# A change to a kernel

A Trainium2 kernel in raw Bass. Each change is traced through the code before it is run; then its result is given, and at the end why.

## The inputs

From the reference program:

~~~python
D_MODEL = 1024
BATCH = 1
SEQ = 2048
DEPTH = 1
DEC_BATCH = 8
DEC_SEQ = 4
PAST_LEN = 2048
PAGE_SIZE = 128
PLE_DIM = 256
N_HEADS_SB = 8
HEAD_DIM_SB = 64
D_SB = N_HEADS_SB * HEAD_DIM_SB
N_GROUPS_MLP = 8
GROUP_DIM_MLP = 64
D_MLP = N_GROUPS_MLP * GROUP_DIM_MLP
D_MIX = D_SB + D_MLP
D_IN = 3 * D_SB + 2 * D_MLP
CHUNK = 128
Q_BLOCK = 128
D_FF = 2816
CONV_W = 3
EPS = 1e-6
SB_BIAS_INIT = -7.0
kernel_name = "hymba_stickbreak_chunkmlp_convffn_ple_step"
_drawn_inputs = setup_inputs
def setup_inputs(seed: int = 0) -> dict:
    key = jax.random.key(seed)
    ks = jax.random.split(key, 28)
    f32 = jnp.float32
    nrm = lambda k, shape, scale: jax.random.normal(k, shape, f32) * scale
    n_pages = PAST_LEN // PAGE_SIZE
    n_used = DEC_BATCH * n_pages
    n_phys = n_used + n_used // 4
    page_table = jax.random.permutation(ks[0], n_phys)[:n_used].reshape(DEC_BATCH, n_pages).astype(jnp.int32)
    return {
        "x_prompt": nrm(ks[1], (BATCH, SEQ, D_MODEL), 1.0),
        "x_sample": nrm(ks[2], (DEC_BATCH, DEC_SEQ, D_MODEL), 1.0),
        "cache_k": nrm(ks[3], (DEPTH, n_phys, PAGE_SIZE, N_HEADS_SB, HEAD_DIM_SB), 1.0),
        "cache_v": nrm(ks[4], (DEPTH, n_phys, PAGE_SIZE, N_HEADS_SB, HEAD_DIM_SB), 1.0),
        "state_conv": nrm(ks[5], (DEPTH, DEC_BATCH, CONV_W - 1, D_FF), 1.0),
        "page_table": page_table,
        "p_prompt": nrm(ks[6], (DEPTH, BATCH, SEQ, PLE_DIM), 1.0),
        "p_sample": nrm(ks[7], (DEPTH, DEC_BATCH, DEC_SEQ, PLE_DIM), 1.0),
        "norm_mix_g": 1.0 + nrm(ks[8], (DEPTH, D_MODEL), 0.1),
        "w_in": nrm(ks[9], (DEPTH, D_MODEL, D_IN), D_MODEL ** -0.5),
        "sb_bias": SB_BIAS_INIT + nrm(ks[24], (DEPTH, N_HEADS_SB), 0.5),
        "gn_sb": 1.0 + nrm(ks[10], (DEPTH, D_SB), 0.1),
        "gn_mlp": 1.0 + nrm(ks[11], (DEPTH, D_MLP), 0.1),
        "w_spatial": nrm(ks[12], (DEPTH, N_GROUPS_MLP, CHUNK, CHUNK), CHUNK ** -0.5),
        "b_spatial": 1.0 + nrm(ks[13], (DEPTH, N_GROUPS_MLP, CHUNK), 0.1),
        "w_out": nrm(ks[14], (DEPTH, D_MIX, D_MODEL), D_MIX ** -0.5),
        "norm_ffn_g": 1.0 + nrm(ks[15], (DEPTH, D_MODEL), 0.1),
        "w_up": nrm(ks[16], (DEPTH, D_MODEL, 2 * D_FF), D_MODEL ** -0.5),
        "conv_w": nrm(ks[17], (DEPTH, CONV_W, D_FF), CONV_W ** -0.5),
        "conv_b": nrm(ks[18], (DEPTH, D_FF), 0.02),
        "w_down": nrm(ks[19], (DEPTH, D_FF, D_MODEL), D_FF ** -0.5),
        "norm_ple_g": 1.0 + nrm(ks[20], (DEPTH, D_MODEL), 0.1),
        "w_ple_gate": nrm(ks[21], (DEPTH, D_MODEL, D_MODEL), D_MODEL ** -0.5),
        "w_ple_proj": nrm(ks[22], (DEPTH, PLE_DIM, D_MODEL), PLE_DIM ** -0.5),
        "final_norm_g": 1.0 + nrm(ks[23], (D_MODEL,), 0.1),
    }
def setup_inputs(seed=0):
    import zlib
    import numpy as np
    out = dict(_drawn_inputs(seed))
    spreads = {}
    factors = {'conv_b': 7.062, 'norm_ple_g': 4.627}
    for name, (base, spread) in spreads.items():
        noise = np.random.default_rng([zlib.crc32(name.encode()), seed]).standard_normal(out[name].shape)
        drawn = base * np.exp(spread * noise) if base else spread * noise
        out[name] = __import__('jax').numpy.asarray(drawn.astype(out[name].dtype))
    for name, factor in factors.items():
        out[name] = (out[name] * factor).astype(out[name].dtype)
    return out
~~~

## The kernel

This version passes the check below. Parts that the changes do not touch are left out, as marked.

~~~python
from contextlib import ExitStack
import concourse.bass as bass
from concourse import mybir
F32 = mybir.dt.float32
F32R = mybir.dt.float32r
I32 = mybir.dt.int32
ALU = mybir.AluOpType
ACT = mybir.ActivationFunctionType
AX = mybir.AxisListType
P = 128
BANK = 512
EPS = 1e-6
CHUNK_COLS = 512
class Alloc:
    def __init__(self, nc, ctx, phase):
        self.nc, self.ctx, self.phase, self.sems = nc, ctx, phase, []
    def sb(self, name, shape, dt=F32):
        return self.ctx.enter_context(self.nc.sbuf_tensor(f"{self.phase}_{name}", shape, dt))
    def bank(self, name, shape=(P, BANK)):
        return self.ctx.enter_context(self.nc.psum_tensor(f"{self.phase}_{name}", list(shape), F32))
    def sem(self, name):
        self.sems.append(self.nc.alloc_semaphore(name=f"{self.phase}_{name}"))
        return self.sems[-1]
# ... lines 24 to 74 left out
                nc.tensor.transpose(ps[:, 0:P], rows[:, :], keep["ident"][:, :]).then_inc(turned, 1)
# ... lines 76 to 79 left out
G_MIX, G_OUT, G_FFN, G_PLE, G_FIN, CONV_W0, CONV_B0 = 0, 8, 16, 24, 32, 40, 106
def project_mlp(nc, keep, T, D):
    NT = 17
    with ExitStack() as ctx:
# ... lines 84 to 90 left out
        x_hi = [m.sb(f"x_hi{n}", [P, 8, P], F32R) for n in range(2)]
        x_lo = [m.sb(f"x_lo{n}", [P, 8, P], F32R) for n in range(2)]
# ... lines 93 to 125 left out
        sq_done, rms_done, xT_ready, vm_ready, u_ready, v_ready, osq_done = (
# ... lines 127 to 149 left out
        def load_half(eng, n):
            c, half = divmod(n, 2)
# ... lines 152 to 159 left out
        with nc.Block() as block:
# ... lines 161 to 224 left out
                        last = nc.tensor.transpose(ps_x[:, k * P:(k + 1) * P], x_raw[s][:, k * P:(k + 1) * P], keep["ident"][:, :])
# ... lines 226 to 228 left out
                        last = nc.tensor.transpose(ps_p[:, k * P:(k + 1) * P], p_raw[s][:, k * P:(k + 1) * P], keep["ident"][:, :])
# ... lines 230 to 274 left out
                            last = nc.tensor.transpose((ps_mix, ps_o)[half][:, g * P:(g + 1) * P], ws[:, 4 * half + g, :], keep["ident"][:, :])
                        last.then_inc(s_turned, 1)
                    nc.tensor.transpose(ps_p[:, 2 * P:2 * P + 8], bs_raw[:, :], keep["ident"][0:8, 0:8]).then_inc(s_turned, 1)
# ... lines 278 to 349 left out
            def _(dve):
                def mean_square(t, s):
                    dve.wait_ge(sq_done, 2 * t + 2)
                    nc.vector.tensor_tensor(x_ms[s][:, :], x_sq[s][:, 0:1], x_sq[s][:, 1:2], ALU.add).then_inc(ms_done, 1)
# ... lines 354 to 356 left out
                    nc.vector.tensor_scalar(keep["rs"][:, bass.ds(t, 1)], x_rs[s][:, :], 1.0, None, ALU.mult)
# ... lines 358 to 421 left out
def project_qk(nc, keep, T, D):
    with ExitStack() as ctx:
# ... lines 424 to 428 left out
        x_hi = [m.sb(f"x_hi{n}", [P, 8, P], F32R) for n in range(2)]
        x_lo = [m.sb(f"x_lo{n}", [P, 8, P], F32R) for n in range(2)]
# ... lines 431 to 437 left out
        w_hi_done, w_lo_done, rs_done, hi_ready, lo_ready, k_proj, q_proj, k_ready, q_ready, k_turned, q_turned, kT_ready, qT_ready = (
# ... lines 439 to 443 left out
        KT, QT = (D[n].rearrange("(k p) t -> p k t", p=P) for n in ("KT", "QT"))
# ... lines 445 to 448 left out
        with nc.Block() as block:
            @block.sync
            def _(sp):
                def load(at, s):
                    sp.dma_start(xT[s][:, :, :], XT[:, :, bass.ds(at, P)]).then_inc(x_loaded[s], 16)
                def store(count, at, s, which):
                    ready, src, dst, stored = (kT_ready, kT, KT, kT_stored) if which == "k" else (qT_ready, qT, QT, qT_stored)
# ... lines 456 to 459 left out
                for n in range(4):
                    c, half = n // 2, n % 2
# ... lines 462 to 491 left out
                        last = nc.tensor.transpose(out[:, kt * P:(kt + 1) * P], src[:, kt * P:(kt + 1) * P], keep["ident"][:, :])
# ... lines 493 to 546 left out
            def _(dve):
                def prepare(n, s, loads, rs_at):
# ... lines 549 to 552 left out
                    rs = keep["rs"][:, bass.ds(rs_at, 1)]
# ... lines 554 to 557 left out
                def turned(n, s, which, stores):
                    signal, ready, src, dst, stored, own = (
# ... lines 560 to 597 left out
def attend(nc, keep, T, D, join):
    HEADS, NQ, LAG = 8, 16, 3
    STEPS = HEADS * NQ
# ... lines 601 to 614 left out
    groups = [1 + s % NQ // 4 for s in range(STEPS)]
# ... lines 616 to 670 left out
    with ExitStack() as ctx:
# ... lines 672 to 678 left out
        bias, minus_bias = ([m.sb(f"{n}{s}", [P, 1]) for s in range(2)] for n in ("bias", "minus_bias"))
        oT = [m.sb(f"oT{s}", [64, BANK]) for s in range(2)]
        far, warm = m.sb("far", [P, P]), m.sb("warm", [P, 1])
# ... lines 682 to 695 left out
        ps_t = [m.bank(f"ps_t{s}") for s in range(3)]
# ... lines 697 to 699 left out
        o_ready, o_out, made, cast, rest_zeroed = (m.sem(n) for n in ("o_ready", "o_out", "made", "cast", "rest_zeroed"))
# ... lines 701 to 737 left out
        with nc.Block() as block:
# ... lines 739 to 812 left out
            def _(pe):
# ... lines 814 to 842 left out
                def turn(s, r):
                    bank = claim(("turn", s, r))
                    for kt in range(4 * r, min(4 * r + 4, s % NQ + 1)):
                        last = nc.tensor.transpose(bank[:, kt % 4 * P:kt % 4 * P + P], rest[s % 4][:, kt * P:(kt + 1) * P], keep["ident"][:, :])
# ... lines 847 to 860 left out
                def sample_keys(g, k, bi):
                    n = page_slot(g, 0, k, bi)
                    pe.wait_ge(page_loaded[n], 16 * page_loads(g, 0, k, bi))
                    bank = claim(("key", g, k, bi))
                    for hp in range(4):
                        last = nc.tensor.transpose(bank[:, hp * P:(hp + 1) * P], slots[n][:, hp * P:(hp + 1) * P], keep["ident"][:, :])
                    last.then_inc(filled, 1)
                def sample_logits(g, pair):
# ... lines 869 to 871 left out
                    bank = claim(("z", g, pair))
# ... lines 873 to 877 left out
                def sample_new(g):
                    bank = claim(("new", g))
# ... lines 880 to 884 left out
                def sample_turn(g, r):
                    pe.wait_ge(weighted, 2 * g + 1)
                    bank = claim(("turn_s", g, r))
                    for kt in range(4):
                        last = nc.tensor.transpose(bank[:, kt * P:(kt + 1) * P], beta_s[:, (4 * r + kt) * P:(4 * r + kt + 1) * P], keep["ident"][:, :])
                    last.then_inc(filled, 1)
                def sample_turn_new(g):
                    pe.wait_ge(weighted, 2 * g + 2)
                    bank = claim(("turn_new", g))
                    nc.tensor.transpose(bank[0:4 * PB, 0:P], a_new[:, :], keep["ident"][:, :]).then_inc(filled, 1)
                def sample_sum(g, k):
# ... lines 896 to 900 left out
                    bank = claim(("sum", g, k))
# ... lines 902 to 909 left out
                def sample_mix(g):
                    pe.wait_ge(owned, g + 1)
                    bank = claim(("mix", g))
# ... lines 913 to 953 left out
            def _(act):
# ... lines 955 to 960 left out
                def sigmoid(t, g):
# ... lines 962 to 967 left out
                    nc.scalar.activation(rest[t % 4][:, c0:c0 + w - skip], ps_z[at % 2][:, skip:w], ACT.Sigmoid, scale=-1.0,
                                         bias=minus_bias[t // NQ % 2][:, :]).then_inc(b_done, 1)
# ... lines 970 to 977 left out
                def sample_sigmoids(g, u):
                    if u < KEY_UNITS and u % 4 == 3:
# ... lines 980 to 982 left out
                        nc.scalar.activation(beta_s[:, 2 * P * (u // 4):2 * P * (u // 4 + 1)], bank_of(key)[:, 0:2 * P], ACT.Sigmoid,
                                             bias=row_bias[:, :]).then_inc(emptied_by(key), 1)
# ... lines 985 to 1046 left out
            def _(dve):
# ... lines 1048 to 1073 left out
                def product(s):
                    r = rest[s % 4][:, 0:keys_of(s) - 1][:, ::-1]
                    dve.wait_ge(b_done, granule(s, granules[s] - 1) + 3)
                    nc.vector.tensor_tensor_scan(r, r, r, 1.0, ALU.mult, ALU.min).then_inc(product_done, 1)
# ... lines 1078 to 1081 left out
                def sample_masks():
                    ident = keep["ident"]
# ... lines 1084 to 1090 left out
                    for q in range(3):
                        done = nc.vector.tensor_reduce(earlier[:, q:q + 1], row_query[:, q + 1:4], AX.X, ALU.add)
# ... lines 1093 to 1118 left out
                def sample_sums(g, u):
                    if U_SUM <= u < U_MIX:
# ... lines 1121 to 1127 left out
                        if u == U_MIX - 1:
                            dve.wait_ge(summed, n + 1)
                            nc.vector.tensor_tensor(own[:, :].rearrange("p (h d) -> p h d", h=8), own[:, :].rearrange("p (h d) -> p h d", h=8),
                                                    row_head[:, :].unsqueeze(2).to_broadcast([P, 8, 64]), ALU.mult).then_inc(owned, 1)
# ... lines 1132 to 1141 left out
                nc.vector.tensor_copy(ident_b[:, :], keep["ident"][:, :]).then_inc(cast, 1)
                dve.wait_ge(made, 2)
                nc.vector.tensor_copy(far_b[:, :], far[:, :]).then_inc(cast, 1)
                first_operands()
                for t in range(STEPS + LAG + 2):
# ... lines 1147 to 1150 left out
                    if has(t - 1):
                        product(t - 1)
# ... lines 1153 to 1157 left out
                    for half in range(2):
                        part, h = t % NQ - PART_AT[half], t // NQ + 1 - half
                        if 0 <= part < 3 and h < HEADS:
                            operands(2 * h + half, part)
def finish_tokens(nc, keep, T, D, join):
    NB, TB, NJ = 5, 416, 22
    SLABS, UNITS = 88, 76
    O_AT, U_AT, D_AT, P_AT = 0, 8, 52, 76
# ... lines 1166 to 1177 stand in the diff
        raw = join["raw"]
        w_hi = [m.sb(f"w_hi{n}", [P, 1024], F32R) for n in range(4)]
        w_lo = [m.sb(f"w_lo{n}", [P, 1024], F32R) for n in range(4)]
        p_raw = m.sb("p_raw", [P, 2, TB])
        rs_sb = m.sb("rs_sb", [P, TB])
        ssum, sq, rs = (m.sb(n, [P, TB]) for n in ("ssum", "sq", "rs"))
        gate = m.sb("gate", [P, TB + 2])
# ... lines 1185 to 1196 stand in the diff
        raw_loaded, mix_loaded = join["raw_loaded"], join["mix_loaded"]
        hi_split, lo_split, slab_done, acc_free = (m.sem(n) for n in ("hi_split", "lo_split", "slab_done", "acc_free"))
        h_loaded, p_loaded, st_loaded, st_turned, st_ready, carry_zero = (
            m.sem(n) for n in ("h_loaded", "p_loaded", "st_loaded", "st_turned", "st_ready", "carry_zero"))
        mix_scaled, mix_hi, mix_lo = (m.sem(n) for n in ("mix_scaled", "mix_hi", "mix_lo"))
        mix_sq, mix_added, mix_sum, mix_rms, mix_rs = (m.sem(n) for n in ("mix_sq", "mix_added", "mix_sum", "mix_rms", "mix_rs"))
        sq_done, s_added, xhi_done, xlo_done, sum_ready, rms_done, rs_done = (
# ... lines 1204 to 1211 stand in the diff
            T[n][0].rearrange("(k p) n -> p k n", p=P) for n in ("w_out", "w_up", "w_down", "w_ple_gate", "w_ple_proj"))
        XT, PT, MIXT = (D[n].rearrange("(k p) t -> p k t", p=P) for n in ("XT", "PT", "MIXT"))
        def col(n, count=1):
            return keep["cols"][:, bass.ds(n, count)]
        STEPS, STEPS_LAST = 5, 11
        with nc.Block() as block:
            @block.sync
            def _(sp):
# ... lines 1220 to 1227 left out
                def out_loads(b):
                    q4 = b * (SLABS // 4)
                    for k in range(4 if isinstance(b, int) else 0, 8):
                        slab(q4, O_AT + k, w_out[:, :, k * P:(k + 1) * P])
                def other_loads(b):
                    q4 = b * (SLABS // 4)
                    with sp.Fori(0, NJ // 2) as jj:
                        for e in range(2):
                            for part in range(2):
                                n = sp.snap(part * NJ * P + (2 * jj + e) * P)
                                slab(q4 + jj, U_AT + 2 * e + part, w_up[:, :, bass.ds(n, P)])
                    for mt in range(8):
                        for r in range(3):
                            kt = (8 * r, min(8 * r + 8, NJ))
                            slab(q4, D_AT + 3 * mt + r, w_down[:, kt[0]:kt[1], mt * P:(mt + 1) * P])
                    for q in range(4):
                        for e in range(2):
# ... lines 1245 to 1250 stand in the diff
                    out_loads(b + 1)
                other_loads(NB - 1)
                sp.wait_ge(rows_copied, 6)
                sp.dma_start(T["conv_prompt"][0, 0], out_rows[0:2, :]).then_inc(rows_stored, 16)
                sp.dma_start(T["conv_sample"][0].rearrange("b w f -> (b w) f"), out_rows[2:18, :]).then_inc(rows_stored, 16)
# ... lines 1256 to 1260 left out
            def _(pe):
# ... lines 1262 to 1264 left out
                    pe.wait_ge(lo_split, 4 * q4 + k + 5)
                    pe.wait_ge(acc_free, units)
                def mean_square(value):
# ... lines 1268 to 1273 stand in the diff
                def product(q4, k, unit, mov_hi, mov_lo, order=range(8), ready=None, groups={}, b=None):
                    for i, kt in enumerate(order):
                        if ready:
                            pe.wait_ge(ready[0], ready[1] + i + 1)
                        last = split_product(nc, acc[unit % 4][:, 0:TB], tile_of(w_hi[k % 4], kt), tile_of(w_lo[k % 4], kt),
                                             mov_hi[:, kt, :], mov_lo[:, kt, :], i == 0, i == 7)
                        if i == 7:
                            last.then_inc(slab_done, 1)
                        if i in groups:
                            turn_out(b, groups[i])
                def first_half(mt):
                    take(0, O_AT + mt, OU + mt + 1)
                    for i, kt in enumerate(MIX_ORDER[:4]):
                        if mt == 0:
                            pe.wait_ge(mix_lo, i + 1)
                        split_product(nc, acc[mt][:, 0:TB], tile_of(w_hi[mt], kt), tile_of(w_lo[mt], kt),
                                      f_hi[:, MIX_AT + kt, :], f_lo[:, MIX_AT + kt, :], i == 0, False)
                def second_half(mt):
                    for i, kt in enumerate(MIX_ORDER[4:]):
                        if mt == 0:
                            pe.wait_ge(mix_lo, i + 5)
                        last = split_product(nc, acc[mt][:, 0:TB], tile_of(w_hi[mt], kt), tile_of(w_lo[mt], kt),
                                             f_hi[:, MIX_AT + kt, :], f_lo[:, MIX_AT + kt, :], False, i == 3)
                    last.then_inc(slab_done, 1)
                def out_products(b, behind):
                    q4, u0 = b * (SLABS // 4), b * UNITS
# ... lines 1300 to 1316 stand in the diff
                        for n in range(4):
                            take(q4, U_AT + n, u + UU + n + 1)
                            product(q4, U_AT + n, UU + n, x_hi, x_lo, ready=(xlo_done, 16 * b) if first and n == 0 else None)
                            if first and n == 0:
                                mean_square(21 * b + 7)
                    up_pair(q4, u0, True)
                    with pe.Fori(1, NJ // 2) as jj:
                        up_pair(q4 + jj, u0 + 4 * jj)
                    for mt in range(8):
                        for r in range(3):
# ... lines 1327 to 1330 left out
                            if mt == 0:
                                pe.wait_ge(flo_done, NJ * b + (NJ - 1 if r < 2 else NJ))
                            for kt in range(8 * r, min(8 * r + 8, NJ)):
                                k = (D_AT + 3 * mt + r) % 4
                                done = split_product(nc, acc[(DU + mt) % 4][:, 0:TB], tile_of(w_hi[k], kt % 8), tile_of(w_lo[k], kt % 8),
                                                     f_hi[:, kt, :], f_lo[:, kt, :], kt == 0, kt == NJ - 1)
# ... lines 1337 to 1346 stand in the diff
                        if q == 0:
                            pe.wait_ge(p_lo, b + 1)
                        k = (P_AT + 3 * q + 2) % 4
                        for e in range(2):
                            for kt in range(2):
                                at = kt * 2 * P + e * P
                                done = split_product(nc, acc[(PU + 4 * q + 2 + e) % 4][:, 0:TB], w_hi[k][:, at:at + P], w_lo[k][:, at:at + P],
                                                     f_hi[:, kt, :], f_lo[:, kt, :], kt == 0, kt == 1)
                        done.then_inc(slab_done, 1)
                pe.sem_inc(slab_done, 4)
                pe.sem_inc(y_turned, 1)
# ... lines 1358 to 1362 left out
                for j in range(NJ):
                    done = nc.tensor.transpose(ps_t[0][:, 16 * j:16 * j + 16], state_raw[:, j * P:(j + 1) * P], keep["ident"][0:16, 0:16])
                done.then_inc(st_turned, 1)
                for mt in range(4):
                    second_half(mt)
                out_products(0, False)
                with pe.Fori(0, NB - 1) as b:
# ... lines 1370 to 1386 stand in the diff
                    if last and k >= SLABS:
                        return
                    act.wait_ge(raw_loaded[k % 4], 16 * (q4 + k // 4 + 1))
                    act.wait_ge(slab_done, 4 * q4 + k + 1)
                    nc.scalar.activation(w_hi[k % 4][:, :], raw[k % 4][:, :], ACT.Copy).then_inc(hi_split, 1)
                def square(b, norm, mt, ready, value):
                    act.wait_ge(ready, value)
                    if mt >= 2:
                        act.wait_ge(s_added, 21 * b + 7 * norm + mt - 1)
                    nc.scalar.activation((ssum if mt == 0 else sq)[:, :], h[:, mt, :], ACT.Square).then_inc(sq_done, 1)
# ... lines 1397 to 1402 stand in the diff
                    act.wait_ge(acc_free, UNITS * b + unit + mt + 5)
                    nc.scalar.activation(x_hi[:, mt, :], h[:, mt, :], ACT.Copy, scale=col(gain + mt)).then_inc(xhi_done, 1)
                    square(b, norm, mt, acc_free, UNITS * b + unit + mt + 5)
                    if before and mt == 7:
                        high(*before)
                def mix_high(b, i):
# ... lines 1409 to 1411 left out
                    if kt < 4:
                        act.wait_ge(mix_scaled, 4 * b + kt + 1)
                        nc.scalar.activation(f_hi[:, MIX_AT + kt, :], mix[:, kt, :], ACT.Copy).then_inc(mix_hi, 1)
                    else:
                        nc.scalar.activation(f_hi[:, MIX_AT + kt, :], mix[:, kt, :], ACT.Copy, scale=col(G_OUT + kt)).then_inc(mix_hi, 1)
# ... lines 1417 to 1424 left out
                def mix_root(b):
                    act.wait_ge(mix_sum, b + 1)
                    nc.scalar.activation(rs_sb[:, :], ps_sum[:, 0:TB], ACT.Sqrt, bias=keep["eps"][:, :]).then_inc(mix_rms, 1)
                def load_x(b, at):
                    wait_apart(act, mix_lo, 8 * b + 8)
                    act.dma_start(mix[:, :, :], XT[:, :, bass.ds(at, TB)]).then_inc(h_loaded, 16)
                    act.dma_start(p_raw[:, :, :], PT[:, :, bass.ds(at, TB)]).then_inc(p_loaded, 16)
# ... lines 1432 to 1441 stand in the diff
                    act.dma_start(dst, y[n % 4][0:w, :]).then_inc(y_stored[n % 4], 16)
# ... lines 1443 to 1459 stand in the diff
                        nxt = act.snap(b * TB + TB)
                        load_mix(nxt)
                    root(b, 0)
                    steps = (STEPS * (NB - 1) * NJ) if last else STEPS * NJ * b
                    per = STEPS_LAST if last else STEPS
                    with act.Fori(0, NJ // 2) as jj:
                        for e in range(2):
                            j = 2 * jj + e
                            high(q4 + jj, U_AT + 2 * e + 4)
                            wait_apart(act, conv_step, steps + per * (j + 1))
                            nc.scalar.activation(c[e][:, 0:TB], c[e][:, 0:TB], ACT.Gelu_apprx_tanh, bias=col(CONV_B0 + j)).then_inc(gelu_done, 1)
                            high(q4 + jj, U_AT + 2 * e + 5)
                            wait_apart(act, f_ready, NJ * b + j + 1)
                            nc.scalar.activation(f_hi[:, bass.ds(j, 1), :], u[e][:, 0:TB].unsqueeze(1), ACT.Copy).then_inc(fhi_done, 1)
                    for mt in range(8):
# ... lines 1475 to 1480 stand in the diff
                            mix_root(b + 1)
                    root(b, 1)
                    for q in range(4):
                        for e in range(2):
                            if q < 2 and not last:
                                mix_high(b + 1, 4 * q + 2 * e)
                                mix_high(b + 1, 4 * q + 2 * e + 1)
# ... lines 1488 to 1493 stand in the diff
                            if e == 1 and q < 3:
                                high(q4, P_AT + 3 * q + 6, last)
                            square(b, 2, 2 * q + e, h_ready, 8 * b + 2 * q + e + 1)
                        if q == 3:
# ... lines 1498 to 1504 stand in the diff
                high(0, 1)
                for kt in range(4):
                    mix_square(0, kt)
                high(0, 2)
                mix_root(0)
                high(0, 3)
# ... lines 1511 to 1513 left out
                out_acts(0, None)
                with act.Fori(0, NB - 1) as b:
                    at = act.snap(b * TB)
# ... lines 1517 to 1529 stand in the diff
            def _(dve):
                def low(q4, k, last=False):
                    if last and k >= SLABS:
                        return
                    dve.wait_ge(hi_split, 4 * q4 + k + 1)
                    nc.vector.tensor_tensor(w_lo[k % 4][:, :], raw[k % 4][:, :], f32(w_hi[k % 4][:, :]), ALU.subtract).then_inc(lo_split, 1)
                def done(q4, k):
                    dve.wait_ge(slab_done, 4 * q4 + k + 5)
                def mult(out, a, b):
                    return nc.vector.tensor_tensor(out, a, b, ALU.mult)
                def copy(out, a):
                    return nc.vector.tensor_scalar(out, a, 1.0, None, ALU.mult)
                def add_square(b, norm, mt):
                    if mt:
                        dve.wait_ge(sq_done, 24 * b + 8 * norm + mt + 1)
                        if mt >= 2:
                            dve.wait_ge(s_added, 21 * b + 7 * norm + mt - 1)
                        nc.vector.tensor_tensor(ssum[:, :], ssum[:, :], sq[:, :], ALU.add).then_inc(s_added, 1)
                def add_residual(b, norm, mt, unit):
                    if norm == 0 and mt % 4 == 0 and not isinstance(b, int):
                        dve.wait_ge(y_turned, 8 * b + mt - 3)
                    nc.vector.tensor_tensor(h[:, mt, :], acc[(unit + mt) % 4][:, 0:TB], (h if norm else mix)[:, mt, :], ALU.add)\
                        .then_inc(acc_free, 1)
                def low_residual(b, norm, mt, gain):
                    dve.wait_ge(xhi_done, 16 * b + 8 * norm + mt + 1)
                    nc.vector.scalar_tensor_tensor(x_lo[:, mt, :], h[:, mt, :], col(gain + mt), f32(x_hi[:, mt, :]),
                                                   ALU.mult, ALU.subtract).then_inc(xlo_done, 1)
                    add_square(b, norm, mt)
                def residual(b, norm, mt, unit, gain, between=None):
                    add_residual(b, norm, mt, unit)
                    if between and mt < 7:
                        low(*between)
                    low_residual(b, norm, mt, gain)
                    if between and mt == 7:
                        low(*between)
                def inverse(b, norm):
                    dve.wait_ge(rms_done, 3 * b + norm + 1)
                    nc.vector.reciprocal(rs[:, :], rs[:, :]).then_inc(rs_done, 1)
                    dve.wait_ge(rs_done, 3 * b + norm + 1)
# ... lines 1569 to 1573 left out
                def mix_inverse(b):
                    dve.wait_ge(mix_rms, b + 1)
                    nc.vector.reciprocal(rs_sb[:, :], rs_sb[:, :]).then_inc(mix_rs, 1)
                def mix_scale(b, kt):
                    if kt == 0:
                        dve.wait_ge(mix_rs, b + 1)
                    nc.vector.scalar_tensor_tensor(mix[:, kt, :], mix[:, kt, :], col(G_OUT + kt), rs_sb[:, :],
                                                   ALU.mult, ALU.mult).then_inc(mix_scaled, 1)
                def mix_low(b, i):
                    kt = MIX_ORDER[i]
                    dve.wait_ge(mix_hi, 8 * b + i + 1)
                    if kt >= 4:
                        nc.vector.scalar_tensor_tensor(f_lo[:, MIX_AT + kt, :], mix[:, kt, :], col(G_OUT + kt),
                                                       f32(f_hi[:, MIX_AT + kt, :]), ALU.mult, ALU.subtract).then_inc(mix_lo, 1)
# ... lines 1588 to 1614 stand in the diff
                        residual(b, 0, mt, OU, G_FFN, (q4, O_AT + mt + 4))
                def other_steps(b, last):
                    q4 = b * (SLABS // 4)
                    steps = (STEPS * (NB - 1) * NJ) if last else STEPS * NJ * b
                    per = STEPS_LAST if last else STEPS
                    def conv(out, src, width, base, start):
                        win = (lambda n: src[:, n:n + width]) if width != 4 else (lambda n: src[:, :, n:n + 4])
                        dve.wait_ge(conv_step, base + start)
                        nc.vector.tensor_scalar(out, win(0), col(CONV_W0 + jcol[0]), None, ALU.mult).then_inc(conv_step, 1)
                        for tap in (1, 2):
                            dve.wait_ge(conv_step, base + start + tap)
                            nc.vector.scalar_tensor_tensor(out, win(tap), col(CONV_W0 + NJ * tap + jcol[0]), out,
                                                           ALU.mult, ALU.add).then_inc(conv_step, 1)
                    jcol = [None]
                    def up_pair(q4, jj, first=False):
                        for e in range(2):
# ... lines 1631 to 1633 left out
                            if first and e == 0:
                                inverse(b, 0)
                                for n in range(4):
                                    dve.wait_ge(y_stored[n], 32 * b + 16)
# ... lines 1638 to 1640 left out
                            if not last:
                                mult(gate[:, 2:TB + 2], g_acc[:, 0:TB], rs[:, :]).then_inc(acc_free, 1)
# ... lines 1643 to 1646 left out
                            else:
# ... lines 1648 to 1650 left out
                                mult(gate[:, 2:tp + 2], g_acc[:, 0:tp], rs[:, 0:tp]).then_inc(conv_step, 1)
# ... lines 1652 to 1668 left out
                            dve.wait_ge(fhi_done, NJ * b + j + 1)
# ... lines 1670 to 1674 left out
                    for mt in range(8):
# ... lines 1676 to 1683 left out
                        if mt == 7:
                            dve.wait_ge(p_loaded, 16 * b + 16)
                            nc.vector.tensor_copy(f_hi[:, 0:2, :], p_raw[:, :, :]).then_inc(p_hi, 1)
                            dve.wait_ge(p_hi, b + 1)
                            nc.vector.tensor_tensor(f_lo[:, 0:2, :], p_raw[:, :, :], f32(f_hi[:, 0:2, :]), ALU.subtract).then_inc(p_lo, 1)
                    for q in range(4):
                        for e in range(2):
                            if q + e == 0:
                                inverse(b, 1)
                            done(q4, P_AT + 3 * q + e)
                            mult(c[e][:, 0:TB], acc[(PU + 4 * q + e) % 4][:, 0:TB], rs[:, :]).then_inc(acc_free, 1)
                            low(q4, P_AT + 3 * q + e + 4, last)
# ... lines 1696 to 1700 left out
                        done(q4, P_AT + 3 * q + 2)
                        for e in range(2):
                            mt = 2 * q + e
                            dve.wait_ge(sig_done, 8 * b + mt + 1)
# ... lines 1705 to 1715 stand in the diff
                for i in range(4):
                    mix_low(0, i)
                low(0, 1)
                for kt in range(1, 4):
                    mix_add(0, kt)
                low(0, 2)
                mix_inverse(0)
                low(0, 3)
# ... lines 1724 to 1729 left out
                nc.vector.tensor_copy(state[:, :, :].rearrange("p j t -> p (j t)"), ps_t[0][:, 0:16 * NJ]).then_inc(st_ready, 1)
                out_steps(0, False)
                with dve.Fori(0, NB - 1) as b:
# ... lines 1733 to 1741 stand in the diff
    with ExitStack() as ctx:
        m = Alloc(nc, ctx, "keep")
        keep = {
            "ident": m.sb("ident", [P, P]), "mean1024": m.sb("mean1024", [P, P]), "mean512": m.sb("mean512", [P, P]),
            "eps": m.sb("eps", [P, 1]), "cols": m.sb("cols", [P, P]), "rs": m.sb("rs", [P, 17]),
# ... lines 1747 to 1749 left out
        project_mlp(nc, keep, T, D)
        project_qk(nc, keep, T, D)
        j = Alloc(nc, ctx, "join")
        with ExitStack() as ahead:
            a = Alloc(nc, ahead, "ahead")
            join = {"mix": a.sb("mix", [P, 8, 416]), "raw": [a.sb(f"raw{n}", [P, 1024]) for n in range(4)],
                    "raw_loaded": [j.sem(f"raw_loaded{n}") for n in range(4)], "mix_loaded": j.sem("mix_loaded")}
        attend(nc, keep, T, D, join)
        finish_tokens(nc, keep, T, D, join)
# ... lines 1759 to 1764 left out
def kernel(**inputs):
# ... lines 1766 to 1769 left out
    arrays, T = {}, {}
    for name, value in inputs.items():
        a = np.ascontiguousarray(value)
        arrays[f"in_{name}_dram"] = a
        T[name] = nc.dram_tensor(f"in_{name}_dram", a.shape, mybir.dt.from_np(a.dtype), kind="ExternalInput").ap()
    for name, shape in _OUTS:
        T[name] = nc.dram_tensor(f"out_{name}_dram", shape, F32, kind="ExternalOutput").ap()
# ... lines 1777 to 1779 left out
~~~

## The check

Each version is built for the chip and then run in the instruction-level simulator with its race detector on. The run must end, and the outputs must be finite and agree with the reference within bounds. A version can fail by a data race, a semaphore race, a deadlock, NaN or inf, wrong values, a read of memory that it has not written, or a refusal by the build. The simulator fills memory that was never written with NaN and refuses most reads of bytes that still belong to an earlier tile.

## Change 1, to the kernel above

~~~diff
--- before.py
+++ after.py
@@ -1166,12 +1166,13 @@
     OU, UU, DU, PU = 0, 8, 52, 60
     MIX_ORDER = (4, 5, 6, 7, 0, 1, 2, 3)
     MIX_AT = 2
-    TURNS = {2: {5: 0, 7: 1}, 3: {1: 2, 3: 3, 5: 4, 7: 5}, 4: {1: 6, 3: 7}}
+    TURNS_OUT = {1: {5: 3, 7: 4}, 2: {1: 5, 4: 6, 6: 7}}
+    TURNS_PLE = {0: {3: 0, 6: 1}, 1: {3: 2}}
+    NBANK_T = 3
     with ExitStack() as ctx:
         m = Alloc(nc, ctx, "pf")
         m.sb("held", [P, 8 * TB + 4 * 1024])
         mix = join["mix"]
-        g_row = m.sb("g_row", [P, 1024])
         h = m.sb("h", [P, 8, TB])
         x_hi, x_lo = (m.sb(n, [P, 8, TB], F32R) for n in ("x_hi", "x_lo"))
         f_hi, f_lo = (m.sb(n, [P, NJ, TB], F32R) for n in ("f_hi", "f_lo"))
@@ -1185,12 +1186,15 @@
         gate_s = m.sb("gate_s", [P, 8, 6])
         c = [m.sb(f"c{n}", [P, BANK]) for n in range(2)]
         u = [m.sb(f"u{n}", [P, BANK]) for n in range(2)]
+        g_row = m.sb("g_row", [P, 1024])
+        rs_tok = m.sb("rs_tok", [P, 4])
+        warm = m.sb("warm", [P, 1])
         carry = m.sb("carry", [P, NJ, 2])
         state = m.sb("state", [P, NJ, 16])
         last_rows = m.sb("last_rows", [P, NJ, 18])
         acc = [m.bank(f"acc{n}") for n in range(4)]
         ps_sum = m.bank("ps_sum")
-        ps_t = [m.bank(f"ps_t{n}") for n in range(2)]
+        ps_t = [m.bank(f"ps_t{n}") for n in range(NBANK_T)]
         state_raw = h[0:16, :, :].rearrange("p k t -> p (k t)")[:, 0:NJ * P]
         out_rows = mix[0:18, :, :].rearrange("p k t -> p (k t)")[:, 0:NJ * P]
         y = [c[0], c[1], u[0], u[1]]
@@ -1204,8 +1208,8 @@
             m.sem(n) for n in ("sq_done", "s_added", "xhi_done", "xlo_done", "sum_ready", "rms_done", "rs_done"))
         conv_step, gelu_done, f_ready, fhi_done, flo_done = (
             m.sem(n) for n in ("conv_step", "gelu_done", "f_ready", "fhi_done", "flo_done"))
-        p_hi, p_lo, sig_done, h_ready, y_ready, y_turned, y_copied = (
-            m.sem(n) for n in ("p_hi", "p_lo", "sig_done", "h_ready", "y_ready", "y_turned", "y_copied"))
+        p_hi, p_lo, sig_done, h_ready, g_loaded, y_turned, y_scaled = (
+            m.sem(n) for n in ("p_hi", "p_lo", "sig_done", "h_ready", "g_loaded", "y_turned", "y_scaled"))
         y_stored = [m.sem(f"y_stored{n}") for n in range(4)]
         rows_turned, rows_copied, rows_stored = m.sem("rows_turned"), m.sem("rows_copied"), m.sem("rows_stored")
         w_out, w_up, w_down, w_gate, w_proj = (
@@ -1245,6 +1249,7 @@
                             slab(q4, P_AT + 3 * q + e, w_gate[:, :, (2 * q + e) * P:(2 * q + e + 1) * P])
                         slab(q4, P_AT + 3 * q + 2, w_proj[:, :, 2 * q * P:2 * (q + 1) * P])
                 sp.dma_start(state_raw, T["state_conv"][0].rearrange("b w f -> (b w) f")).then_inc(st_loaded, 16)
+                sp.dma_start(g_row[:, :], T["final_norm_g"].rearrange("(a n) -> a n", a=1).to_broadcast([P, 1024])).then_inc(g_loaded, 16)
                 out_loads(0)
                 with sp.Fori(0, NB - 1) as b:
                     other_loads(b)
@@ -1268,6 +1273,12 @@
                     pe.wait_ge(s_added, value)
                     nc.tensor.matmul(ps_sum[:, 0:TB], ones[0][:, :], ssum[:, :], start=True, stop=True).then_inc(sum_ready, 1)
                 ones = [keep["mean1024"]]
+                def token_mean_square(b):
+                    pe.wait_ge(s_added, 21 * b + 21)
+                    for tt in range(4):
+                        w = P if tt < 3 else 32
+                        done = nc.tensor.matmul(ps_sum[0:w, tt:tt + 1], ssum[:, tt * P:tt * P + w], ones[0][:, 0:1], start=True, stop=True)
+                    done.then_inc(sum_ready, 1)
                 def mix_mean_square(b):
                     pe.wait_ge(mix_added, 3 * b + 3)
                     nc.tensor.matmul(ps_sum[:, 0:TB], keep["mean512"][:, :], c[0][:, 0:TB], start=True, stop=True).then_inc(mix_sum, 1)
@@ -1300,17 +1311,25 @@
                     for mt in range(0 if behind else 4, 8):
                         take(q4, O_AT + mt, u0 + OU + mt + 1)
                         product(q4, O_AT + mt, OU + mt, f_hi[:, MIX_AT:MIX_AT + 8, :], f_lo[:, MIX_AT:MIX_AT + 8, :], MIX_ORDER,
-                                (mix_lo, 8 * b) if mt == 0 else None, TURNS.get(mt, {}) if behind else {}, b - 1)
+                                (mix_lo, 8 * b) if mt == 0 else None, TURNS_OUT.get(mt, {}) if behind else {}, b - 1)
                         if mt == 0 and behind:
-                            mean_square(21 * b)
+                            token_mean_square(b - 1)
                 def turn_out(b, n):
                     half, tt = divmod(n, 4)
                     w = P if tt < 3 else 32
-                    pe.wait_ge(y_ready, 8 * b + 4 * half + 4)
-                    pe.wait_ge(y_copied, 8 * b + n + 1)
+                    pe.wait_ge(h_ready, 8 * b + 4 * half + 4)
+                    pe.wait_ge(y_scaled, 8 * b + (n - NBANK_T + 2 if n >= NBANK_T else 1))
                     for k in range(4):
-                        done = nc.tensor.transpose(ps_t[n % 2][0:w, k * P:(k + 1) * P], h[:, 4 * half + k, tt * P:tt * P + w], keep["ident"][:, :])
+                        done = nc.tensor.transpose(ps_t[n % NBANK_T][0:w, k * P:(k + 1) * P], h[:, 4 * half + k, tt * P:tt * P + w], keep["ident"][:, :])
                     done.then_inc(y_turned, 1)
+                def turn_rows(n):
+                    if n < NBANK_T:
+                        pe.wait_ge(y_scaled, 8 * (NB - 1) + 1)
+                    else:
+                        pe.wait_ge(rows_copied, n - NBANK_T + 1)
+                    for j in range(4 * n, min(4 * n + 4, NJ)):
+                        done = nc.tensor.transpose(ps_t[n % NBANK_T][0:18, (j % 4) * P:(j % 4 + 1) * P], last_rows[:, j, :], keep["ident"][:, :])
+                    done.then_inc(rows_turned, 1)
                 def other_products(b, last):
                     q4, u0 = b * (SLABS // 4), b * UNITS
                     def up_pair(q4, u, first=False):
@@ -1337,10 +1356,15 @@
                             done.then_inc(slab_done, 1)
                         if mt == 4 and not last:
                             mix_mean_square(b + 1)
+                        if 1 <= mt < 7 and last:
+                            turn_rows(mt - 1)
+                    if last:
+                        pe.wait_ge(rows_copied, 6)
                     for q in range(4):
                         for e in range(2):
                             take(q4, P_AT + 3 * q + e, u0 + PU + 4 * q + e + 1)
-                            product(q4, P_AT + 3 * q + e, PU + 4 * q + e, x_hi, x_lo, ready=(xlo_done, 16 * b + 8) if q + e == 0 else None)
+                            product(q4, P_AT + 3 * q + e, PU + 4 * q + e, x_hi, x_lo, ready=(xlo_done, 16 * b + 8) if q + e == 0 else None,
+                                    groups=TURNS_PLE[e] if q == 3 else {}, b=b)
                             if q + e == 0:
                                 mean_square(21 * b + 14)
                         take(q4, P_AT + 3 * q + 2, u0 + PU + 4 * q + 4)
@@ -1370,17 +1394,9 @@
                     other_products(b, False)
                     out_products(b + 1, True)
                 other_products(NB - 1, True)
-                mean_square(21 * NB)
-                for n in range(8):
+                token_mean_square(NB - 1)
+                for n in range(3, 8):
                     turn_out(NB - 1, n)
-                for n in range(6):
-                    if n < 2:
-                        pe.wait_ge(y_copied, 8 * NB + n + 1)
-                    else:
-                        pe.wait_ge(rows_copied, n - 1)
-                    for j in range(4 * n, min(4 * n + 4, NJ)):
-                        done = nc.tensor.transpose(ps_t[n % 2][0:18, (j % 4) * P:(j % 4 + 1) * P], last_rows[:, j, :], keep["ident"][:, :])
-                    done.then_inc(rows_turned, 1)
             @block.scalar
             def _(act):
                 def high(q4, k, last=False):
@@ -1397,6 +1413,9 @@
                 def root(b, norm):
                     act.wait_ge(sum_ready, 3 * b + norm + 1)
                     nc.scalar.activation(rs[:, :], ps_sum[:, 0:TB], ACT.Sqrt, bias=keep["eps"][:, :]).then_inc(rms_done, 1)
+                def token_root(b):
+                    act.wait_ge(sum_ready, 3 * b + 3)
+                    nc.scalar.activation(rs_tok[:, :], ps_sum[:, 0:4], ACT.Sqrt, bias=keep["eps"][:, :]).then_inc(rms_done, 1)
                 def residual(b, norm, mt, unit, gain, before=None):
                     if before and mt < 7:
                         high(*before)
@@ -1432,10 +1451,7 @@
                 def way_out(b, at, last, n):
                     half, tt = divmod(n, 4)
                     w = P if tt < 3 else 32
-                    act.wait_ge(y_turned, 8 * b + n + 2)
-                    act.wait_ge(y_stored[n % 4], 32 * b + 16 * half + 16)
-                    nc.scalar.activation(y[n % 4][0:w, :], ps_t[n % 2][0:w, :], ACT.Copy).then_inc(y_copied, 1)
-                    act.wait_ge(y_copied, 8 * b + n + 3)
+                    act.wait_ge(y_scaled, 8 * b + n + 2)
                     cols = slice(half * BANK, (half + 1) * BANK)
                     dst = (T["y_sample"].rearrange("b t d -> (b t) d")[:, cols] if last and tt == 3 else
                            T["y_prompt"][0][bass.ds(at + tt * P, w), cols])
@@ -1443,17 +1459,23 @@
                 def out_acts(b, behind_at):
                     q4 = b * (SLABS // 4)
                     if behind_at is not None:
-                        root(b - 1, 2)
-                        for cast, groups in ((4, ()), (5, (0, 1)), (6, (2, 3))):
-                            high(q4, O_AT + cast)
-                            for n in groups:
-                                way_out(b - 1, behind_at, False, n)
-                    for mt in range(8):
-                        residual(b, 0, mt, OU, G_FFN, (q4, O_AT + mt + 4) if mt >= 4 or behind_at is None else None)
-                        if behind_at is not None and mt < 4:
-                            if mt == 1:
-                                high(q4, O_AT + 7)
-                            way_out(b - 1, behind_at, False, 4 + mt)
+                        token_root(b - 1)
+                        high(q4, O_AT + 4)
+                        for n in range(4):
+                            way_out(b - 1, behind_at, False, n)
+                        for mt in range(4):
+                            residual(b, 0, mt, OU, G_FFN)
+                            if mt < 2:
+                                high(q4, O_AT + 5 + mt)
+                                way_out(b - 1, behind_at, False, 4 + 2 * mt)
+                                way_out(b - 1, behind_at, False, 5 + 2 * mt)
+                        high(q4, O_AT + 7)
+                    for mt in range(4 if behind_at is not None else 0, 8):
+                        residual(b, 0, mt, OU, G_FFN, (q4, O_AT + mt + 4))
+                def rows_copy(n):
+                    w = min(4, NJ - 4 * n) * P
+                    act.wait_ge(rows_turned, n + 1)
+                    nc.scalar.activation(out_rows[:, n * BANK:n * BANK + w], ps_t[n % NBANK_T][0:18, 0:w], ACT.Copy).then_inc(rows_copied, 1)
                 def other_acts(b, last):
                     q4 = b * (SLABS // 4)
                     if not last:
@@ -1475,6 +1497,8 @@
                         for r in range(2):
                             high(q4, D_AT + 3 * mt + r + 4)
                         residual(b, 1, mt, DU, G_PLE, (q4, D_AT + 3 * mt + 6))
+                        if 1 <= mt < 7 and last:
+                            rows_copy(mt - 1)
                         if mt < 4 and not last:
                             mix_square(b + 1, mt)
                         if mt == 5 and not last:
@@ -1488,6 +1512,8 @@
                             high(q4, P_AT + 3 * q + e + 4, last)
                             act.wait_ge(acc_free, UNITS * b + PU + 4 * q + e + 5)
                             nc.scalar.activation(c[e][:, 0:TB], c[e][:, 0:TB], ACT.Sigmoid).then_inc(sig_done, 1)
+                        if q == 3:
+                            nc.scalar.activation(warm[:, :], keep["eps"][:, :], ACT.Sqrt)
                         if q == 2 and not last:
                             load_x(b + 1, nxt)
                         for e in range(2):
@@ -1498,7 +1524,6 @@
                             high(q4, P_AT + 3 * q + 6, last)
                 for n in range(4):
                     act.sem_inc(y_stored[n], 16)
-                act.sem_inc(y_copied, 2)
                 high(0, 0)
                 for i in range(4):
                     mix_high(0, i)
@@ -1517,13 +1542,9 @@
                     other_acts(b, False)
                     out_acts(b + 1, at)
                 other_acts(NB - 1, True)
-                root(NB - 1, 2)
+                token_root(NB - 1)
                 for n in range(8):
                     way_out(NB - 1, (NB - 1) * TB, True, n)
-                for n in range(6):
-                    w = min(4, NJ - 4 * n) * P
-                    act.wait_ge(rows_turned, n + 1)
-                    nc.scalar.activation(out_rows[:, n * BANK:n * BANK + w], ps_t[n % 2][0:18, 0:w], ACT.Copy).then_inc(rows_copied, 1)
                 for n in range(4):
                     act.wait_ge(y_stored[n], 32 * NB + 16)
             @block.vector
@@ -1588,27 +1609,36 @@
                     else:
                         nc.vector.tensor_tensor(f_lo[:, MIX_AT + kt, :], mix[:, kt, :], f32(f_hi[:, MIX_AT + kt, :]), ALU.subtract)\
                             .then_inc(mix_lo, 1)
-                def normalise(b, mt):
-                    nc.vector.scalar_tensor_tensor(h[:, mt, :], h[:, mt, :], col(G_FIN + mt), rs[:, :], ALU.mult, ALU.mult)\
-                        .then_inc(y_ready, 1)
+                def token_inverse(b):
+                    dve.wait_ge(rms_done, 3 * b + 3)
+                    nc.vector.reciprocal(rs_tok[:, :], rs_tok[:, :]).then_inc(rs_done, 1)
+                    dve.wait_ge(rs_done, 3 * b + 3)
+                def scale_out(b, n):
+                    half, tt = divmod(n, 4)
+                    w = P if tt < 3 else 32
+                    dve.wait_ge(y_turned, 8 * b + n + 2)
+                    dve.wait_ge(y_stored[n % 4], 32 * b + 16 * half + 16)
+                    nc.vector.scalar_tensor_tensor(y[n % 4][0:w, :], ps_t[n % NBANK_T][0:w, :], rs_tok[0:w, tt:tt + 1],
+                                                   g_row[0:w, half * BANK:(half + 1) * BANK], ALU.mult, ALU.mult).then_inc(y_scaled, 1)
                 def out_steps(b, behind):
                     q4 = b * (SLABS // 4)
                     if behind:
-                        inverse(b - 1, 2)
-                        for mt in range(8):
-                            normalise(b - 1, mt)
-                            if mt == 3:
-                                low(q4, O_AT + 4)
-                        for k in range(5, 7):
-                            low(q4, O_AT + k)
+                        dve.wait_ge(g_loaded, 16)
+                        token_inverse(b - 1)
+                        for n in range(3):
+                            scale_out(b - 1, n)
+                        low(q4, O_AT + 4)
+                        scale_out(b - 1, 3)
                     dve.wait_ge(h_loaded, 16 * b + 16)
                     for mt in range(4 if behind else 0):
                         done(q4, O_AT + mt)
                         add_residual(b, 0, mt, OU)
-                        if mt:
-                            low_residual(b, 0, mt - 1, G_FFN)
+                        low_residual(b, 0, mt, G_FFN)
+                        if mt < 2:
+                            scale_out(b - 1, 4 + 2 * mt)
+                            low(q4, O_AT + 5 + mt)
+                            scale_out(b - 1, 5 + 2 * mt)
                     if behind:
-                        low_residual(b, 0, 3, G_FFN)
                         low(q4, O_AT + 7)
                     for mt in range(4 if behind else 0, 8):
                         done(q4, O_AT + mt)
@@ -1705,11 +1735,15 @@
                             mult(u[e][:, 0:TB], c[e][:, 0:TB], acc[(PU + 4 * q + 2 + e) % 4][:, 0:TB]).then_inc(acc_free, 1)
                             dve.wait_ge(acc_free, UNITS * b + PU + 4 * q + 2 + e + 5)
                             nc.vector.tensor_tensor(h[:, mt, :], h[:, mt, :], u[e][:, 0:TB], ALU.add).then_inc(h_ready, 1)
-                            if e == 1 and q < 3:
-                                low(q4, P_AT + 3 * q + 6, last)
-                            add_square(b, 2, mt)
-                            if e == 1 and q == 3:
-                                low(q4, P_AT + 3 * q + 6, last)
+                            if q < 3:
+                                if e == 1:
+                                    low(q4, P_AT + 3 * q + 6, last)
+                                add_square(b, 2, mt)
+                        if q == 3:
+                            add_square(b, 2, 6)
+                            add_square(b, 2, 7)
+                            low(q4, P_AT + 3 * q + 6, last)
+                dve.sem_inc(y_scaled, 1)
                 dve.sem_inc(acc_free, 4)
                 dve.sem_inc(lo_split, 4)
                 low(0, 0)
@@ -1733,9 +1767,10 @@
                     other_steps(b, False)
                     out_steps(b + 1, True)
                 other_steps(NB - 1, True)
-                inverse(NB - 1, 2)
-                for mt in range(8):
-                    normalise(NB - 1, mt)
+                dve.wait_ge(g_loaded, 16)
+                token_inverse(NB - 1)
+                for n in range(8):
+                    scale_out(NB - 1, n)
 def program(nc, T):
     D = {n: nc.dram_tensor(n, s, F32, kind="Internal").ap() for n, s in
          (("XT", (1024, 2080)), ("PT", (256, 2080)), ("MIXT", (1024, 2080)), ("QT", (512, 2048)), ("KT", (512, 2048)))}
~~~

### Trace

1. Inventory, in diff order.
 - Turn tables split into `TURNS_OUT` and `TURNS_PLE`; `NBANK_T = 3`.
 - `g_row` moves after `u`; `rs_tok` [P,4] and `warm` [P,1] are new; `ps_t` grows to three banks.
 - `y_ready`, `y_copied` become `g_loaded`, `y_scaled`.
 - SP loads `g_row`.
 - PE gains `token_mean_square` and `turn_rows`; `turn_out` has new waits; three turns move into the PLE products; row turns move into the last down phase.
 - ACT gains `token_root`, `rows_copy` and a warm Sqrt; `way_out` only stores; `out_acts` is reordered.
 - DVE gains `token_inverse` and `scale_out`; `normalise` goes; `out_steps`, the q == 3 squares and the tail change.

2. Space. PSUM holds 4 `acc` + `ps_sum` + 3 `ps_t` = 8 banks of 2 KiB, exactly full. In SBUF, `g_row` only moves, and `rs_tok` and `warm` add 20 bytes before padding. The printed tensors sum to 29696+13312+26624+73216+32768+3328+1664+4992+1672+192+8192+4096+176+1408+1584 = 202920, plus about 3,700 for `keep`, giving about 206,600. The Trainium skill's SBUF page gives about 208 KiB usable, so about 6 KB remains. `held` still comes first and covers `mix` and `raw`.

3. Does the token statistic compute the right thing? `matmul(ps_sum[0:w, tt:tt+1], ssum[:, tt*P:tt*P+w], ones[0][:, 0:1])` gives, per token, the sum over partitions times 1/1024. For tt=3, w=32 and columns 384:416, the end of TB. Each has start=True in one bank; the PSUM page of the Trainium skill says this clears bits and not data, so columns 0 to 2 survive. Then `y = ps_t * rs_tok * g_row`, with `g_row` columns `half * BANK` matching h blocks 4*half+k. The product is h * rs * g, as before.

4. Does `token_root` read unwritten PSUM? It reads `ps_sum[:, 0:4]`; column 3 on partitions 32..127 is not written by tt=3. `mean_square(21*b+14)` wrote `ps_sum[:, 0:TB]` on all partitions earlier in the same batch. Those stale values are nonnegative, the root has eps, and `rs_tok[0:w, tt:tt+1]` with w=32 never uses them. They are finite and unused.

5. `ps_sum` and `ssum` reuse. PE waits `s_added >= 21b+21`, which comes after DVE's `inverse(b,1)` and hence after ACT's read in root(b,1). The next write, `mean_square(21*b+7)` of the next batch, needs adds issued after `token_inverse`, which waits `rms_done >= 3b+3`. ACT's `square(b,0,0)` overwrites `ssum` only after `token_root` waited `sum_ready`. The counts remain three per batch for `sum_ready`, `rms_done` and `rs_done`.

6. Turn and scale counts. `y_turned` and `y_scaled` both start at 1. Turn n brings 8b+n+2, the value `scale_out` awaits; scale n brings 8b+n+2, awaited by `way_out`. Turn n>=3 reuses the bank of n-3, whose scale brings 8b+n-1; the code waits 8b+n-3+2 = 8b+n-1. Turn n<3 waits 8b+1, all scales of batch b-1. For b=0 the value 1 is there at once: can turn 0 overwrite the state transposes in `ps_t[0]`? It also waits `h_ready >= 4`, raised by DVE long after its state copy in the same FIFO.

7. Does h survive until turned? Turns 0..2 run in q=3 after `h_ready >= 8b+4`; blocks 0..3 are final after q=1. New writes to h wait `y_turned >= 8b+mt-3`: at mt=0 this is 8(b-1)+5, turn 3; at mt=4 it is 8(b-1)+9, turn 7. Both halves are protected.

8. Deadlock in the out phase, run by hand.
 - PE: product 0, token statistic, product 1 with turn 3 (needs scale 0) and turn 4 (scale 1), product 2 with turns 5, 6, 7 (scales 2, 3, 4).
 - DVE: inverse, scales 0..2 on turns made earlier, low 4 (ACT's high 4 needs slab 0), scale 3 (turn 3). Add 0 needs slab 0 and turn 3; low_residual 0 needs ACT's x_hi after `way_out` 3, already enabled. Scale 4 needs turn 4 and store 0. That releases turn 7 while slab 2 is half done.
 - ACT then does high 5 (slab 1 done), stores 4 and 5. DVE does low 5, scale 5 (turn 5), add 1 and low_residual 1; ACT's residual 1 stands after `way_out` 5.
 - Scale 6 needs turn 6, low 6 needs high 6, which needs slab 2, now free to finish. Scale 7 follows turn 7; slab 3 releases high 7 and low 7.
 - PE product 4 needs add 0 and low 4.
 There is no cycle. The hi and lo splits both remain in order 4, 5, 6, 7.

9. y tiles. `scale_out` writes c and u on DVE after waiting `y_stored[n%4] >= 32b+16*half+16`: the previous batch's stores for half 0, store n-4 for half 1. Earlier readers are DVE itself, closed by its waits on `acc_free` and `sq_done`, and the ACT sigmoid closed by `sig_done`. The next up phase waits `32*b+16`. Each semaphore has one store in flight.

10. `rs_tok`: reciprocal is followed by a wait on `rs_done`, so the same-engine read after write is guarded. ACT rewrites it only after `way_out` 7 of the prior batch saw scale 7. `g_row` is read behind `g_loaded >= 16`. The DVE instruction has one PSUM tensor, and its SBUF operands start at partition 0; legal. `warm` has no reader, and `keep["eps"]` is long written.

11. q == 3 squares. DVE now makes h 6 and h 7, then adds 6 and 7. ACT square 6 needs the add of 5; square 7 needs the add of 6, which DVE reaches after h 7, itself needing only the already issued sigmoids and slab 87. Then ACT high 91 and DVE low 91 follow. No cycle.

12. Row turns in the last batch. n<3 waits `y_scaled >= 33`: batch 3's last scale gives 24+7+2 = 33. n>=3 waits `rows_copied >= n-2`, exactly the copy of n-3. At down step mt, PE turns mt-1 and ACT copies mt-1; turn 3 (mt=4) needs copy 0 (mt=1). The later `wait_ge(rows_copied, 6)` needs copy 5 at mt=6, which ACT reaches without any PLE product. Turns 0..2 of batch 4 then find the banks free.

13. Is `last_rows` complete, and is `mix` free? The writes to `last_rows` lie in omitted DVE lines. PE has waited `flo_done >= NJ*b+NJ` at mt=0, which follows all pairs' gate work in DVE order, and `take` waits on still later DVE increments. `mix` was last read by `add_residual(4,0,7)`, whose `acc_free` ACT awaited; `load_mix` and `load_x` are skipped when last. `out_rows` is then stored by SP after `rows_copied` 6.

14. Tail. PE: token statistic, turns 3..7; DVE: scales 0..7; ACT: root, stores 0..7. Turn 7 needs scale 4, which needs store 0, which needs scale 0. The chain advances, and `32*NB+16` is reached.

15. Weighing: no fault was found. The riskiest new access is the `turn_rows` read of `last_rows` in the down phase, closed by `pe.wait_ge(flo_done, ...)` as far as the printed lines show. Next is the partly stale `ps_sum` column, closed by the full-width `mean_square`. The forecast is a pass, with residual risk in the omitted lines.

Verdict before the run: it passes the check (chance of passing: 85 in 100).

### Result

The version passed the check.

## Why change 1 passed

A near version deadlocked:

~~~text
DeadlockException: Deadlock detected!
simulate(): machine quiescent with 34 timeline(s) still parked — deadlock:
  core 0 I-14655: parked on SemWait { wait: SyncWait { sync_type: semaphore, id: 186, ant_name: Some("pf_lo_split"), wait_mode: sem_ge_reg, wait_value: None, wait_reg: Some("SP_tmp_14652") }, receive_overhead_ns: 0 }
  core 0 I-16305: parked on SemWait { wait: SyncWait { sync_type: semaphore, id: 221, ant_name: Some("pf_y_scaled"), wait_mode: sem_ge_reg, wait_value: None, wait_reg: Some("PE_tmp_16302") }, receive_overhead_ns: 29 }
[cut]
~~~

From that version to this one:

~~~diff
--- before.py
+++ after.py
@@ -1744,4 +1744,5 @@
                             add_square(b, 2, 7)
                             low(q4, P_AT + 3 * q + 6, last)
+                dve.sem_inc(y_scaled, 1)
                 dve.sem_inc(acc_free, 4)
                 dve.sem_inc(lo_split, 4)
~~~

The easiest place to break is the first output turn. In batch 0, `TURNS_PLE[0]` makes PE run `turn_out(0, 0)` inside the q = 3 PLE products. There it waits `y_scaled` for `8 * b + 1` = 1. The first ordinary increment comes from `scale_out(0, 0)`, which itself waits `y_turned >= 2`. `pe.sem_inc(y_turned, 1)` supplies only 1, and the second increment must come from that same turn. `dve.sem_inc(y_scaled, 1)` opens the circle. With it, scale n of batch b brings the count to 8b+n+2, so every wait in `turn_out`, `turn_rows` and `way_out` names the intended scale.

The near version differs only by that line. Its message shows I-16305 parked on `pf_y_scaled` with a PE register, and I-14655 parked on `pf_lo_split` with an SP register. The first is likely the batch 0 turn, since the wait value is not printed. SP's wait is likely the consequence: with PE stopped, `slab_done` stops, the splits stop, and no raw slot comes free. The deciding rule comes from the code: a wait offset by one needs an initial increment that does not depend on the waiter's work at or behind that wait. The message confirms the parked wait.

On a chip. No chip run of this version is shown, and a pass in the simulator leaves that open.

The trace in hindsight. The forecast was right. Step 6 decided it: both counters start at 1, turn 0 of batch 0 needs 1, and scale n brings 8b+n+2. Recounted, the reuse wait for n>=3 is 8b+n-1, the value of scale n-3, and `turn_rows` waits for 33 = 24+7+2. Step 6 did not quote the seed or ask what happens without it. Step 13 rested partly on the left-out writes to `last_rows`; the pass settles that doubt for the simulator, as it does the stale column of step 4.

To carry over. When a change replaces the semaphore by which a consumer frees a PSUM bank, compute the first wait of the first trip and find an increment that reaches it without the waiter's own work at or behind that wait. Then check that this seed matches the offset in every other wait on that semaphore.
